# Buffer placement for the final-normalisation staging tiles and the weight-slot rotation in the last expert pair

A Trainium2 kernel in Tile, reviewed for correctness before it was run.

## The reference

~~~python
import jax
import jax.numpy as jnp
from jax import lax
import numpy as np
D_MODEL = 2048
BATCH = 1
SEQ = 256
DEPTH = 1
ATT_HEADS = 8
ATT_KV_HEADS = 2
HEAD_DIM = 128
IDX_HEADS = 8
IDX_DIM = 64
TOPK_MAX = 256
Q_BLOCK = 128
ROPE_THETA = 10000.0
ATT_SCALE = HEAD_DIM ** -0.5
IDX_SCALE = (IDX_HEADS * IDX_DIM) ** -0.5
HG_HEADS = 8
HG_KEY_DIM = 128
HG_VAL_DIM = 128
HG_CHUNK = 64
N_GROUPS = 4
EXPERTS_PER_GROUP = 8
N_EXPERTS = N_GROUPS * EXPERTS_PER_GROUP
EXPERT_FF = D_MODEL // 4
EPS = 1e-6
IN_SPLITS = (ATT_HEADS * HEAD_DIM, ATT_KV_HEADS * HEAD_DIM, ATT_KV_HEADS * HEAD_DIM,
             IDX_HEADS * IDX_DIM, IDX_DIM, IDX_HEADS,
             HG_HEADS * HG_KEY_DIM, HG_HEADS * HG_KEY_DIM, HG_HEADS * HG_VAL_DIM, HG_HEADS * HG_VAL_DIM,
             D_MODEL, D_MODEL)
IN_WIDTH = sum(IN_SPLITS)
kernel_name = 'hybrid_dsa_hgrn2_hmoe_block'
def rmsnorm(x, g):
    xf = x.astype(jnp.float32)
    y = xf * lax.rsqrt(jnp.mean(xf * xf, axis=-1, keepdims=True) + EPS)
    return (y * g.astype(jnp.float32)).astype(x.dtype)
def ada_norm(x, g, shift, scale):
    return rmsnorm(x, g) * (1 + scale[:, None]) + shift[:, None]
def split_cols(z):
    parts = []
    off = 0
    for w in IN_SPLITS:
        parts.append(z[..., off:off + w])
        off += w
    return parts
def rope_tables(positions, dim):
    inv = jnp.power(ROPE_THETA, -jnp.arange(0, dim, 2, dtype=jnp.float32) / dim)
    ang = positions.astype(jnp.float32)[..., None] * inv
    return jnp.cos(ang), jnp.sin(ang)
def apply_rope(x, cos, sin):
    xf = x.astype(jnp.float32)
    half = x.shape[-1] // 2
    x1, x2 = xf[..., :half], xf[..., half:]
    c, s = cos[:, :, None], sin[:, :, None]
    return jnp.concatenate([x1 * c - x2 * s, x2 * c + x1 * s], axis=-1).astype(x.dtype)
def dsa_attention(q, k, v, q_idx, k_idx, w_idx):
    b, s = q.shape[0], q.shape[1]
    n_blk = s // Q_BLOCK
    topk = min(TOPK_MAX, s // 4)
    k_idx32 = k_idx.astype(jnp.float32)
    key_pos = jnp.arange(s)
    def to_blocks(a):
        return jnp.moveaxis(a.reshape((b, n_blk, Q_BLOCK) + a.shape[2:]), 1, 0)
    def block(args):
        qb, qib, wib, start = args
        t = start + jnp.arange(Q_BLOCK)
        causal = key_pos[None, :] <= t[:, None]
        dots = jnp.einsum('bqhd,bsd->bqhs', qib.astype(jnp.float32), k_idx32)
        score = jnp.einsum('bqh,bqhs->bqs', wib.astype(jnp.float32) * IDX_SCALE, jax.nn.relu(dots))
        score = jnp.where(causal[None], score, -jnp.inf)
        _, sel = lax.top_k(score, topk)
        valid = sel <= t[None, :, None]
        k_sel = jax.vmap(lambda kb, ib: kb[ib])(k, sel)
        v_sel = jax.vmap(lambda vb, ib: vb[ib])(v, sel)
        logits = jnp.einsum('bqhgd,bqkhd->bhgqk', qb.astype(jnp.float32), k_sel.astype(jnp.float32)) * ATT_SCALE
        logits = jnp.where(valid[:, None, None], logits, -jnp.inf)
        p = jax.nn.softmax(logits, axis=-1)
        return jnp.einsum('bhgqk,bqkhd->bqhgd', p.astype(v.dtype), v_sel)
    starts = jnp.arange(n_blk) * Q_BLOCK
    out = lax.map(block, (to_blocks(q), to_blocks(q_idx), to_blocks(w_idx), starts))
    return jnp.moveaxis(out, 0, 1).reshape(b, s, -1)
def hgrn2_recurrence(q, f_logit, i, lb):
    b, s, h, dk = q.shape
    dv = i.shape[-1]
    n_c = s // HG_CHUNK
    f32 = jnp.float32
    lb = lb.astype(f32)
    q = jax.nn.silu(q.astype(f32))
    f = lb + (1.0 - lb) * jax.nn.sigmoid(f_logit.astype(f32))
    log_f = jnp.log(f)
    k = 1.0 - f
    def chunks(a):
        return a.reshape((b, n_c, HG_CHUNK) + a.shape[2:])
    q, log_f, k, v = chunks(q), chunks(log_f), chunks(k), chunks(i.astype(f32))
    cum = jnp.cumsum(log_f, axis=2)
    cum_last = cum[:, :, -1]
    q_dec = q * jnp.exp(cum)
    k_dec = k * jnp.exp(-cum)
    att = jnp.einsum('bnthk,bnshk->bnhts', q_dec, k_dec)
    tril = jnp.tril(jnp.ones((HG_CHUNK, HG_CHUNK), dtype=bool))
    att = jnp.where(tril, att, 0.0)
    intra = jnp.einsum('bnhts,bnshv->bnthv', att, v)
    k_to_end = k * jnp.exp(cum_last[:, :, None] - cum)
    upd = jnp.einsum('bnshk,bnshv->bnhkv', k_to_end, v)
    def step(state, inp):
        decay, u = inp
        return decay[..., None] * state + u, state
    init = jnp.zeros((b, h, dk, dv), f32)
    _, s_prev = lax.scan(step, init, (jnp.moveaxis(jnp.exp(cum_last), 1, 0), jnp.moveaxis(upd, 1, 0)))
    s_prev = jnp.moveaxis(s_prev, 0, 1)
    inter = jnp.einsum('bnthk,bnhkv->bnthv', q_dec, s_prev)
    return (intra + inter).reshape(b, s, h, dv)
def hier_moe(h, w_rg, b_rg, w_re, b_re, w_gate, w_up, w_down):
    b, s, _ = h.shape
    g_logit = (h @ w_rg).astype(jnp.float32) + b_rg.astype(jnp.float32)
    p_grp, grp = lax.top_k(jax.nn.softmax(g_logit, axis=-1), 1)
    e_logit = ((h @ w_re).astype(jnp.float32) + b_re.astype(jnp.float32)).reshape(b, s, N_GROUPS, EXPERTS_PER_GROUP)
    e_in_grp = jnp.take_along_axis(e_logit, grp[..., None], axis=2)[:, :, 0]
    p_e, e_idx = lax.top_k(jax.nn.softmax(e_in_grp, axis=-1), 2)
    p_e = p_e / jnp.sum(p_e, axis=-1, keepdims=True)
    w_tok = p_grp * p_e
    comb = jnp.sum(jax.nn.one_hot(e_idx, EXPERTS_PER_GROUP, dtype=jnp.float32) * w_tok[..., None], axis=2)
    y = jnp.zeros_like(h)
    for gi in range(N_GROUPS):
        cg = jnp.where(grp == gi, comb, 0.0).astype(h.dtype)
        lo, hi = gi * EXPERTS_PER_GROUP, (gi + 1) * EXPERTS_PER_GROUP
        a = jnp.einsum('bsd,edf->bsef', h, w_gate[lo:hi])
        u = jnp.einsum('bsd,edf->bsef', h, w_up[lo:hi])
        y = y + jnp.einsum('bsef,efd->bsd', jax.nn.silu(a) * u * cg[..., None], w_down[lo:hi])
    return y
def setup_inputs(seed: int = 0) -> dict:
    key = jax.random.key(seed)
    ks = jax.random.split(key, 24)
    f32 = jnp.float32
    def nrm(k, shape, scale):
        return jax.random.normal(k, shape, f32) * scale
    d = D_MODEL
    hgw = HG_HEADS * HG_KEY_DIM
    return {
        'x': nrm(ks[0], (BATCH, SEQ, d), 1.0),
        'c': nrm(ks[1], (BATCH, d), 1.0),
        'positions': (jnp.arange(SEQ, dtype=jnp.int32)[None, :]
                      + jax.random.randint(ks[2], (BATCH, 1), 0, 1024, dtype=jnp.int32)),
        'w_ada': nrm(ks[3], (DEPTH, d, 6 * d), 0.5 * d ** -0.5),
        'b_ada': nrm(ks[4], (DEPTH, 6 * d), 0.02),
        'g_norm1': 1.0 + nrm(ks[5], (DEPTH, d), 0.02),
        'w_in': nrm(ks[6], (DEPTH, d, IN_WIDTH), d ** -0.5),
        'g_head': 1.0 + nrm(ks[7], (DEPTH, HG_HEADS, HG_VAL_DIM), 0.02),
        'hg_lower_bounds': 1.0 + nrm(ks[8], (DEPTH + 1, hgw), 0.1),
        'w_attn_up': nrm(ks[9], (DEPTH, ATT_HEADS * HEAD_DIM, d), (ATT_HEADS * HEAD_DIM) ** -0.5),
        'w_hgrn_up': nrm(ks[10], (DEPTH, HG_HEADS * HG_VAL_DIM, d), (HG_HEADS * HG_VAL_DIM) ** -0.5),
        'w_out': nrm(ks[11], (DEPTH, d, d), d ** -0.5),
        'g_norm2': 1.0 + nrm(ks[12], (DEPTH, d), 0.02),
        'w_router_group': nrm(ks[13], (DEPTH, d, N_GROUPS), d ** -0.5),
        'b_router_group': nrm(ks[14], (DEPTH, N_GROUPS), 0.01),
        'w_router_expert': nrm(ks[15], (DEPTH, d, N_EXPERTS), d ** -0.5),
        'b_router_expert': nrm(ks[16], (DEPTH, N_EXPERTS), 0.01),
        'w_exp_gate': nrm(ks[17], (DEPTH, N_EXPERTS, d, EXPERT_FF), d ** -0.5),
        'w_exp_up': nrm(ks[18], (DEPTH, N_EXPERTS, d, EXPERT_FF), d ** -0.5),
        'w_exp_down': nrm(ks[19], (DEPTH, N_EXPERTS, EXPERT_FF, d), EXPERT_FF ** -0.5),
        'g_final': 1.0 + nrm(ks[20], (d,), 0.02),
    }
def reference(x, c, positions, w_ada, b_ada, g_norm1, w_in, g_head, hg_lower_bounds, w_attn_up, w_hgrn_up,
              w_out, g_norm2, w_router_group, b_router_group, w_router_expert, b_router_expert,
              w_exp_gate, w_exp_up, w_exp_down, g_final):
    b, s, _ = x.shape
    cos_a, sin_a = rope_tables(positions, HEAD_DIM)
    cos_i, sin_i = rope_tables(positions, IDX_DIM)
    lb_all = jnp.cumsum(jax.nn.softmax(hg_lower_bounds.astype(jnp.float32), axis=0), axis=0)
    c_act = jax.nn.silu(c)
    for l in range(DEPTH):
        mod = c_act @ w_ada[l] + b_ada[l]
        sh1, sc1, gt1, sh2, sc2, gt2 = jnp.split(mod, 6, axis=-1)
        h = ada_norm(x, g_norm1[l], sh1, sc1)
        aq, ak, av, iq, ik, iw, hq, hf, hi, hog, ga, gh = split_cols(h @ w_in[l])
        aq = apply_rope(aq.reshape(b, s, ATT_HEADS, HEAD_DIM), cos_a, sin_a)
        aq = aq.reshape(b, s, ATT_KV_HEADS, ATT_HEADS // ATT_KV_HEADS, HEAD_DIM)
        ak = apply_rope(ak.reshape(b, s, ATT_KV_HEADS, HEAD_DIM), cos_a, sin_a)
        av = av.reshape(b, s, ATT_KV_HEADS, HEAD_DIM)
        iq = apply_rope(iq.reshape(b, s, IDX_HEADS, IDX_DIM), cos_i, sin_i)
        ik = apply_rope(ik[:, :, None], cos_i, sin_i)[:, :, 0]
        y_att = dsa_attention(aq, ak, av, iq, ik, iw)
        o_h = hgrn2_recurrence(hq.reshape(b, s, HG_HEADS, HG_KEY_DIM),
                               hf.reshape(b, s, HG_HEADS, HG_KEY_DIM),
                               hi.reshape(b, s, HG_HEADS, HG_VAL_DIM),
                               lb_all[l].reshape(HG_HEADS, HG_KEY_DIM))
        y_hg = rmsnorm(o_h, g_head[l]).astype(x.dtype).reshape(b, s, -1) * jax.nn.silu(hog)
        merged = (jax.nn.sigmoid(ga) * (y_att @ w_attn_up[l])
                  + jax.nn.sigmoid(gh) * (y_hg @ w_hgrn_up[l]))
        x = x + gt1[:, None] * (merged @ w_out[l])
        h2 = ada_norm(x, g_norm2[l], sh2, sc2)
        x = x + gt2[:, None] * hier_moe(h2, w_router_group[l], b_router_group[l], w_router_expert[l],
                                        b_router_expert[l], w_exp_gate[l], w_exp_up[l], w_exp_down[l])
    return rmsnorm(x, g_final)
_first_inputs = setup_inputs
def setup_inputs(seed=0):
    import zlib
    import numpy as np
    out = dict(_first_inputs(seed))
    spreads = {}
    factors = {}
    for name, (base, spread) in spreads.items():
        noise = np.random.default_rng([zlib.crc32(name.encode()), seed]).standard_normal(out[name].shape)
        drawn = base * np.exp(spread * noise) if base else spread * noise
        out[name] = jnp.asarray(drawn.astype(out[name].dtype))
    for name, factor in factors.items():
        out[name] = (out[name] * factor).astype(out[name].dtype)
    return out
_narrow_inputs = setup_inputs
def setup_inputs(seed=0):
    out = dict(_narrow_inputs(seed))
    wider = {'b_ada': 3.13,
     'g_norm1': 6.75,
     'g_head': 12.0,
     'hg_lower_bounds': 12.0,
     'g_norm2': 5.95,
     'b_router_group': 12.0,
     'b_router_expert': 6.86,
     'g_final': 3.24}
    for name, times in wider.items():
        mean = out[name].mean()
        out[name] = (mean + times * (out[name] - mean)).astype(out[name].dtype)
    return out
_drawn_inputs = setup_inputs
def setup_inputs(seed=0):
    import zlib
    import numpy as np
    out = dict(_drawn_inputs(seed))
    spreads = {}
    factors = {}
    for name, (base, spread) in spreads.items():
        noise = np.random.default_rng([zlib.crc32(name.encode()), seed]).standard_normal(out[name].shape)
        drawn = base * np.exp(spread * noise) if base else spread * noise
        out[name] = jnp.asarray(drawn.astype(out[name].dtype))
    for name, factor in factors.items():
        out[name] = (out[name] * factor).astype(out[name].dtype)
    return out
~~~

## The kernel before

This version deadlocked:

~~~text
DeadlockException: Deadlock detected!
Tile moe_t82665_11529 (needed by I-11636, InstTensorTensor from kernel.py::1188) is waiting for a slot of tag 't8' of pool 'big' (bufs=8); all of that tag's slots are held by moe_t82664_11528, out_t81184_5782, out_t81185_5783, out_t81186_5784, out_t81340_6590, out_t81341_6591, out_t81342_6592, out_t81343_6593.
If the tiles on a line above must be live at the same time, raise bufs= for their tag or give some of them another tag.
  line 1219, in kernel: with tile.TileContext(nc) as tc:
~~~

Parts that the change does not touch are left out, as marked.

~~~python
from contextlib import ExitStack
import numpy as np
import concourse.bass as bass
from concourse import mybir
F32 = mybir.dt.float32
F32R = mybir.dt.float32r
I32 = mybir.dt.int32
AF = mybir.ActivationFunctionType
OP = mybir.AluOpType
AX = mybir.AxisListType
PSUM = bass.MemoryType.PSUM
D = 2048
S = 256
KT = D // 128
EPS = 1e-6
ATT_SCALE = 128 ** -0.5
IDX_SCALE = 512 ** -0.5
TOPK = 64
NEG = -1.0e30
LOWEST = -3.0e38
TAKEN = -3.3e38
C_HQ, C_HF, C_HI, C_HOG, C_GA, C_GH = 2120, 3144, 4168, 5192, 6216, 8264
N_EXP, CAP, FF = 32, 64, 512
FIRST_GROUPS = ((0, 2), (2, 2), (4, 4), (8, 4), (12, 4))
FIRST_DVE = (2, 3)
FIRST_HALVES = 1
FIRST_STEPS, PRODUCT_STEPS = 2, 1
ADA_SKIP = 6
ADA_MODES = "PPDDDDDDDDDDDDDD"
ADA_UNITS = []
# ... lines 31 to 33 left out
OUT_CHUNKS = tuple((512 * i, 512) for i in range(4))
GATE2_ROWS = ((), (), (0, 1), (2, 3))
FIRST_COLS = [(0, 512), (512, 512), (1024, 512), (1536, 292), (1828, 292), (2120, 512), (2632, 512),
              (C_HF, 512), (C_HI, 512), (C_HF + 512, 512), (C_HI + 512, 512)][:7 + 2 * FIRST_HALVES]
GATHERS = (2, 2) + (4,) * 7
DOWN_CHUNKS = OUT_CHUNKS
LAST_CHUNKS = DOWN_CHUNKS[:3] + ((1536, 256), (1792, 256))
R2, XG = 7, 18
def _two_pi():
    parts, rest = [], 2 * np.pi
# ... lines 44 to 49 left out
TWO_PI = _two_pi()
K_ID, K_IOTA, K_KEEP = 0, 128, 192
K_U, K_V, K_SU, K_NC, K_INV, K_CH, K_N = 192, 320, 448, 576, 704, 800, 802
# ... lines 53 to 87 left out
PLACES = {}
# ... lines 89 to 103 left out
class Block:
    def __init__(self, nc, tc, a):
        self.nc, self.tc, self.a = nc, tc, a
        with ExitStack() as ctx:
            self.ctx = ctx
            self.cst = ctx.enter_context(tc.tile_pool(name="cst", bufs=1))
            self.big = ctx.enter_context(tc.tile_pool(name="big", bufs=1))
            self.psum = ctx.enter_context(tc.tile_pool(name="ps", bufs=1, space=PSUM))
            self.n = 0
            self.sec = "a"
            with tc.tile_pool(name="dense", bufs=1, reuse_waits="tile") as self.dn:
# ... lines 115 to 120 left out
            with tc.tile_pool(name="moe", bufs=1, reuse_waits="tile") as self.moe:
# ... lines 122 to 125 left out
    def t8(self, shape, dt=F32):
        return self.big.tile(shape, dt, name=self.name("t8"), tag="t8", bufs=8)
    def t2(self, shape, dt=F32, tag="t2"):
        return self.dn.tile(shape, dt, name=self.name("t2"), tag=tag, bufs=25)
    def t1(self, shape, dt=F32):
        return self.dn.tile(shape, dt, name=self.name("t1"), tag="t1", bufs=6)
    def sm(self, shape, dt=F32):
        n = int(np.prod(shape[1:]))
        return self.dn.tile(shape, dt, name=self.name("sm"), tag="sm" if n <= 32 else "smm", bufs=40 if n <= 32 else 8)
    def keep(self, shape, dt=F32):
        return self.cst.tile(shape, dt, name=self.name("c"))
    def keepd(self, shape, dt=F32):
        return self.dn.tile(shape, dt, name=self.name("d"))
# ... lines 139 to 148 left out
    def acc(self):
        return self.psum.tile([128, 512], F32, name=self.name("acc"), tag="acc", bufs=4)
    def misc(self):
        return self.psum.tile([128, 512], F32, name=self.name("ps"), tag="misc", bufs=3)
    def adabank(self):
        return self.psum.tile([128, 512], F32, name=self.name("ada"), tag="ada", bufs=1)
    def unit(self, key):
        array, off, shape = PLACES[key]
        t = self.big.tile(shape, F32, name=self.name("u"), tag="ring", bufs=4)
# ... lines 158 to 192 left out
    def split_w(self, raw, n):
        nc = self.nc
        m = raw.shape[1]
        hi = self.dn.tile([128, m, n], F32R, name=self.name("wr"), tag="wr", bufs=3)
        lo = self.dn.tile([128, m, n], F32R, name=self.name("wl"), tag="wl", bufs=3)
# ... lines 198 to 219 left out
    def prepare(self):
# ... lines 221 to 225 left out
        crow = self.dn.tile([16, 128], F32, name="crow")
# ... lines 227 to 229 left out
        for t in range(2):
            x = self.t8([128, D])
            nc.sync.dma_start(x, a["x"][0, t * 128:(t + 1) * 128, :])
            self.xt.append(x)
        rows = self.dn.tile([128, 128], F32, name="rows")
# ... lines 235 to 238 left out
        grow = self.dn.tile([16, 128], F32, name="grow")
# ... lines 240 to 274 left out
    def first_norm(self):
        nc = self.nc
        self.yT = [self.t8([128, 8, 256]) for _ in range(2)]
        s1 = self.sm([128, 2])
        for t in range(2):
# ... lines 280 to 375 left out
    def first_columns(self):
        self.sec = "first"
        nc, a = self.nc, self.a
        self.hr = [self.t8([128, 8, 256], F32R) for _ in range(2)]
        self.hl = [self.t8([128, 8, 256], F32R) for _ in range(2)]
        self.zi = [self.dn.tile([128, 584], F32, name=self.name("zi"), tag="zi", bufs=2) for _ in range(2)]
        cols = FIRST_COLS
# ... lines 383 to 416 left out
        for g, (j0, nk) in enumerate(groups):
# ... lines 418 to 430 left out
            G = self.sm([128, nk, 2])
# ... lines 432 to 475 left out
    def forget(self, hh, z):
        nc = self.nc
        AB = []
# ... lines 479 to 484 left out
        A, B = AB
# ... lines 486 to 534 left out
    def attention(self):
# ... lines 536 to 600 left out
        for t in range(2):
# ... lines 602 to 607 left out
            self.sec = "att"
        self.yaT = [self.t8([128, 8, 256], F32R) for _ in range(2)]
        for t in range(2):
            nk = 128 * (t + 1)
            for g in range(2):
# ... lines 613 to 619 left out
                P = []
                for i2 in range(2):
# ... lines 622 to 628 left out
                    L = self.t2([128, 2, 256])
# ... lines 630 to 693 left out
    def hgrn(self):
# ... lines 695 to 699 left out
        for i in range(2):
            m = self.t2([128, 4, 128])
            nc.gpsimd.memset(m, 0.0)
            attm.append(m)
        self.yhT = [self.t8([128, 8, 256], F32R) for _ in range(2)]
        state = [None, None]
        late = []
        for hh in range(2):
            for t in range(2):
# ... lines 709 to 731 left out
                T = []
# ... lines 733 to 819 left out
    def merge(self):
        self.sec = "up"
        nc, a = self.nc, self.a
        self.sec = "up"
        self.mT = [[self.t8([128, 8, 256], F32R) for _ in range(2)] for _ in range(2)]
        for c in range(4):
            for k, (w, left) in enumerate((("w_attn_up", self.yaT), ("w_hgrn_up", self.yhT))):
# ... lines 827 to 864 left out
    def project(self):
        self.sec = "out"
        nc, a = self.nc, self.a
        self.router_bias()
        self.x2 = [self.t8([128, D]) for _ in range(2)]
        self.gt2 = self.t8([128, D])
        chunks = OUT_CHUNKS
        ss = [self.sm([128, len(chunks)]) for _ in range(2)]
# ... lines 873 to 911 left out
        assert self.ada_i == 64
        self.xs = [[self.t8([128, D], F32R) for _ in range(2)] for _ in range(2)]
        for c in range(4):
            for t in range(2):
# ... lines 916 to 918 left out
    def route(self, rt):
        self.sec = "route"
        nc = self.nc
        V = nc.vector
        T = lambda n, m: self.sm([128, n, m])
# ... lines 924 to 969 left out
        nc.tensor.matmul(pos[:, 32:64], self.ones, sel[:, 0, :], start=False, stop=True, skip_group_check=True)
        self.pos = self.keep([128, 2, 32])
        V.scalar_tensor_tensor(self.pos, pos[:, 0:64].rearrange("p (t e) -> p t e", t=2), 1.0, sel, op0=OP.add, op1=OP.mult)
        V.tensor_scalar(self.pos, self.pos, -1.0, None, op0=OP.add)
        self.over = self.keep([128, 2, 32])
        V.tensor_scalar(self.over, self.pos, float(CAP) - 0.5, None, op0=OP.is_gt)
        cnt = self.sm([128, 1])
        V.tensor_reduce(cnt, self.over.rearrange("p t e -> p (t e)"), axis=AX.X, op=OP.add)
        V.tensor_mul(self.over, self.over, self.comb)
        ps = self.misc()
        nc.tensor.matmul(ps[:, 0:1], self.ones, cnt, start=True, stop=True)
        self.flag = self.keep([128, 1], I32)
        V.tensor_copy(self.flag, ps[:, 0:1])
        for c in range(4):
            for t in range(2):
                s = slice(512 * c, 512 * c + 512)
                V.scalar_tensor_tensor(self.xs[t][1][:, s], self.x2[t][:, s], self.rstd[:, t:t + 1],
                                       self.xs[t][0][:, s].bitcast(F32), op0=OP.mult, op1=OP.subtract)
    def room(self, shape):
        tag, pool = self.ring_order[self.ring_i % len(self.ring_order)]
        self.ring_i += 1
        bufs = {"ring": 4, "t8": 8, "ring2": R2}[tag]
        return pool.tile(shape, F32, name=self.name("u"), tag=tag, bufs=bufs)
    def slot(self, src, shape):
        t = self.room(shape)
        if shape[2] == 512:
            self.nc.sync.dma_start(t.rearrange("p j f -> p (j f)"), src.rearrange("p j f -> p (j f)"))
        else:
            self.nc.sync.dma_start(t, src)
        return t
    def mt(self, shape, tag, bufs, dt=F32):
        return self.moe.tile(shape, dt, name=self.name(tag), tag=tag, bufs=bufs)
    def experts(self):
        self.sec = "moe"
        nc, a = self.nc, self.a
        V = nc.vector
        mm = nc.tensor.matmul
        self.ring_i = 0
        self.ring_order = [("ring", self.big)] * 4 + [("t8", self.big)] * 1 + [("ring2", self.moe)] * R2
        self.z = self.x2
        gt2 = self.gt2
        iota = self.k[:, K_IOTA:K_IOTA + CAP]
        wg, wu, wd = a["w_exp_gate"], a["w_exp_up"], a["w_exp_down"]
        waiting = None
        for g4, ge in enumerate(GATHERS):
            first = sum(GATHERS[:g4])
            P = []
            for t in range(2):
                p = self.mt([128, ge, CAP], "P", 4, F32R)
                for i in range(ge):
                    e = first + i
                    V.tensor_scalar(p[:, i, :], iota, self.pos[:, t, e:e + 1], None, op0=OP.is_equal)
                P.append(p.rearrange("p e s -> p (e s)"))
            xg = []
            if g4:
                self.gather(P, xg, KT)
            for pr in range(ge // 2):
                e0 = first + 2 * pr
                gT = []
                for i in range(2):
                    e = e0 + i
                    sl = slice((2 * pr + i) * CAP, (2 * pr + i + 1) * CAP)
                    gu = self.acc()
                    for u in range(4):
                        wgu = [self.slot(w[e, u], [128, 4, FF]) for w in (wg, wu)]
                        self.gather(P, xg, 4 * u + 4)
                        for jj in range(4):
                            j = 4 * u + jj
                            for k in range(2):
                                mm(gu[64 * k:64 * k + 64, :], xg[j][:, sl], wgu[k][:, jj, :], start=j == 0, stop=j == KT - 1,
                                   skip_group_check=True)
                    gs = self.mt([128, FF], "gu", 2)
                    V.tensor_copy(gs, gu)
                    ps = self.misc()
                    for f in range(4):
                        nc.tensor.transpose(ps[:, f * 128:(f + 1) * 128], gs[:, f * 128:(f + 1) * 128], self.ident)
                    v = ps.rearrange("p (f s) -> p f s", f=4)
                    si = self.mt([128, 4, CAP], "si", 2)
                    nc.scalar.activation(si, v[:, :, 0:CAP], AF.Silu)
                    h = self.mt([128, 4, CAP], "hT", 4)
                    V.tensor_mul(h, si, v[:, :, CAP:2 * CAP])
                    gT.append(h)
                ps = self.misc()
                for t in range(2):
                    p = self.mt([128, 2, CAP], "Pc", 4)
                    for i in range(2):
                        V.tensor_scalar(p[:, i, :], iota, self.pos[:, t, e0 + i:e0 + i + 1], self.comb[:, t, e0 + i:e0 + i + 1],
                                        op0=OP.is_equal, op1=OP.mult)
                    nc.tensor.transpose(ps[:, t * 128:(t + 1) * 128], p.rearrange("p e s -> p (e s)"), self.ident)
                sc = self.mt([128, 256], "S", 2, F32R)
                V.tensor_scalar(sc, ps[:, 0:256], 0.0, None, op0=OP.is_gt)
                scr = self.mt([128, 256], "Sw", 2)
                cw = self.mt([128, 1], "cw", 2)
                nc.scalar.activation(scr, ps[:, 0:256], AF.Copy, accum_out=cw)
                if e0 == N_EXP - 2:
                    self.prepare_finish()
                last = e0 == N_EXP - 2
                for c0, n in LAST_CHUNKS if last else DOWN_CHUNKS:
                    s = slice(c0, c0 + n)
                    wdd = [self.slot(wd[e0 + i, c0 // 512, :, :, c0 % 512:c0 % 512 + n], [128, 4, n]) for i in range(2)]
                    yp = self.acc()
                    for f in range(4):
                        for i in range(2):
                            mm(yp[64 * i:64 * i + 64, :n], gT[i][:, f, :], wdd[i][:, f, :], start=f == 0, stop=f == 3,
                               skip_group_check=True)
                    raw = self.mt([128, n], "ys", 2)
                    V.scalar_tensor_tensor(raw, yp[:, :n], cw, gt2[:, s], op0=OP.mult, op1=OP.mult)
                    ys = [self.mt([128, n], "yp", 4, F32R) for _ in range(2)]
                    nc.scalar.activation(ys[0], raw, AF.Copy)
                    V.tensor_sub(ys[1], raw, ys[0].bitcast(F32))
                    if waiting:
                        self.scatter(*waiting)
                    waiting = (sc, ys, c0, n, e0)
                if last:
                    self.scatter(*waiting)
        self.overflow(wg, wu, wd, gt2)
        self.finish()
    def overflow(self, wg, wu, wd, gt2):
        nc, tc = self.nc, self.tc
        V = nc.vector
        mm = nc.tensor.matmul
        n = nc.values_load(self.flag[0:1, 0:1], min_val=0, max_val=2 * S)
        with tc.If(n > 0):
            P = []
            for t in range(2):
                p = self.mt([128, 2, 128], "P", 4, F32R)
                V.tensor_scalar(p, self.ident[:, None, :].to_broadcast([128, 2, 128]), 0.0, None, op0=OP.mult)
                V.tensor_copy(p[:, t, :], self.ident)
                P.append(p.rearrange("p e s -> p (e s)"))
            self.ring_i, self.ring_order = 0, [("ring", self.big)] * 2
            room = [self.room([128, 8, 256]) for _ in range(2)]
            self.ring_i, self.ring_order = 0, [("ring2", self.moe)] * R2
            xg = self.gather(P, [], KT, [room[j // 8][:, j % 8, :] for j in range(KT)])
            with tc.For_i(0, N_EXP, 1) as e:
                pg = [self.acc(), self.acc()]
                pu = [self.acc(), self.acc()]
                one = bass.ds(e, 1)
                for u in range(4):
                    wgu = [self.slot(w[one, u].rearrange("o p j f -> p (o j) f"), [128, 4, FF]) for w in (wg, wu)]
                    for jj in range(4):
                        j = 4 * u + jj
                        for t in range(2):
                            for k, ps in ((0, pg), (1, pu)):
                                mm(ps[t], xg[j][:, t * 128:(t + 1) * 128], wgu[k][:, jj, :], start=j == 0, stop=j == KT - 1)
                hT = []
                for t in range(2):
                    h = self.mt([128, FF], "ys", 2)
                    nc.scalar.activation(h, pg[t], AF.Silu)
                    V.tensor_mul(h, h, pu[t])
                    ps = self.misc()
                    for f in range(4):
                        nc.tensor.transpose(ps[:, f * 128:(f + 1) * 128], h[:, f * 128:(f + 1) * 128], self.ident)
                    x = self.mt([128, FF], "gu", 2)
                    V.tensor_copy(x, ps)
                    hT.append(x)
                for c in range(4):
                    s = slice(512 * c, 512 * c + 512)
                    w = self.slot(wd[one, c].rearrange("o p j d -> p (o j) d"), [128, 4, 512])
                    for t in range(2):
                        ps = self.misc()
                        for f in range(4):
                            mm(ps, hT[t][:, f * 128:(f + 1) * 128], w[:, f, :], start=f == 0, stop=f == 3)
                        y = self.mt([128, 512], "ys", 2)
                        V.tensor_mul(y, ps, gt2[:, s])
                        z = self.z[t][:, s]
                        V.scalar_tensor_tensor(z, y, self.over[:, t, one], z, op0=OP.mult, op1=OP.add)
            for c0, n in LAST_CHUNKS:
                self.scale_columns(c0, n)
    def gather(self, P, xg, upto, room=None):
        nc = self.nc
        n = P[0].shape[-1]
        while len(xg) < upto:
            j = len(xg)
            ps = self.misc()
            for t in range(2):
                for i in range(2):
                    nc.tensor.matmul(ps[:, 0:n], self.xs[t][i][:, j * 128:(j + 1) * 128], P[t], start=t == 0 and i == 0,
                                     stop=t == 1 and i == 1)
            x = room[j] if room else self.mt([128, n], "xg", XG)
            nc.scalar.activation(x, ps[:, 0:n], AF.Identity, scale=self.mod["sc2"][:, j:j + 1], bias=self.mod["sh2"][:, j:j + 1])
            xg.append(x)
        return xg
    def scatter(self, sc, ys, c0, n, e0):
        s = slice(c0, c0 + n)
        for t in range(2):
            ps = self.misc()
            for i in range(2):
                self.nc.tensor.matmul(ps[:, :n], sc[:, t * 128:(t + 1) * 128], ys[i], start=i == 0, stop=i == 1)
            self.nc.vector.tensor_add(self.z[t][:, s], self.z[t][:, s], ps[:, :n])
        if e0 == N_EXP - 2:
            self.scale_columns(c0, n)
    def rows_of(self, col):
        dg = self.mt([128, 512], "ys", 2)
        for i in range(4):
            self.nc.vector.tensor_scalar(dg[:, i * 128:(i + 1) * 128], self.ident, col[:, i:i + 1], None, op0=OP.mult)
        ps = self.acc()
        self.nc.tensor.matmul(ps, self.ones, dg, start=True, stop=True)
        return ps
    def prepare_finish(self):
        nc = self.nc
        self.zg = [self.t8([128, D]) for _ in range(2)]
        self.ring_i, self.ring_order = 0, [("ring", self.big)] * 4 + [("ring2", self.moe)] * R2
        self.ss = [self.mt([128, len(LAST_CHUNKS)], "ss", 2) for _ in range(2)]
        self.gf = []
        for c in range(4):
            ps = self.rows_of(self.gfin[:, 4 * c:4 * c + 4])
            for i in range(2):
                x = self.mt([128, 256], "xg", XG)
                nc.scalar.activation(x, ps[:, 256 * i:256 * i + 256], AF.Copy)
                self.gf.append(x)
    def scale_columns(self, c0, n):
        nc = self.nc
        c = [c for c, _ in LAST_CHUNKS].index(c0)
        for t in range(2):
            scr = self.mt([128, n], "ys", 2)
            nc.scalar.activation(scr, self.z[t][:, c0:c0 + n], AF.Square, accum_out=self.ss[t][:, c:c + 1])
        for t in range(2):
            for b in range(c0, c0 + n, 256):
                nc.vector.tensor_mul(self.zg[t][:, b:b + 256], self.z[t][:, b:b + 256], self.gf[b // 256])
    def finish(self):
        self.sec = "fin"
        nc, a = self.nc, self.a
        V = nc.vector
        v = self.mt([128, 2], "s2", 2)
        for t in range(2):
            V.tensor_reduce(v[:, t:t + 1], self.ss[t], axis=AX.X, op=OP.add)
        self.sm = lambda shape, dt=F32: self.moe.tile(shape, dt, name=self.name("sm"), tag="sm", bufs=8)
        r = self.rsqrt(self.mean_eps(v, D), 2)
        for c in range(4):
            s = slice(512 * c, 512 * c + 512)
            nc.scalar.activation(self.zg[0][:, s], self.zg[0][:, s], AF.Copy, scale=r[:, 0:1])
            V.tensor_scalar(self.zg[1][:, s], self.zg[1][:, s], r[:, 1:2], None, op0=OP.mult)
            for t in range(2):
                nc.sync.dma_start(a["out"][0, t * 128:(t + 1) * 128, s], self.zg[t][:, s])
def body(nc, tc, a):
    Block(nc, tc, a)
_INS = ["x", "c", "positions", "w_ada", "b_ada", "g_norm1", "w_in", "g_head", "hg_lower_bounds", "w_attn_up", "w_hgrn_up",
        "w_out", "g_norm2", "w_router_group", "b_router_group", "w_router_expert", "b_router_expert",
        "w_exp_gate", "w_exp_up", "w_exp_down", "g_final"]
def kernel(**inputs):
    import concourse.bacc as bacc
    import concourse.tile as tile
    from concourse.bass_utils import run_bass_kernel_spmd
    nc = bacc.Bacc("TRN2", target_bir_lowering=False, num_devices=1)
    arrays = {n: np.ascontiguousarray(inputs[n]) for n in _INS}
    arrays |= packed(arrays)
    arrays["consts"] = constants()
    a = {n: nc.dram_tensor(n, v.shape, mybir.dt.from_np(v.dtype), kind="ExternalInput").ap() for n, v in arrays.items()}
    a["out"] = nc.dram_tensor("out", (1, S, D), F32, kind="ExternalOutput").ap()
    with tile.TileContext(nc) as tc:
        body(nc, tc, a)
    r = run_bass_kernel_spmd(nc, [arrays], core_ids=[0])
    return r.results[0]["out"]
~~~

## The change

The two `zg` tiles hold the last residual times the final gain until the row scale is known. The change takes them from the weight ring `ring2` of the `moe` pool instead of from the `t8` tag, where `x2`, `gt2` and `xs` already hold seven of the eight slots. The rotation for the remaining weight loads is shortened by two `ring2` entries, so the last down projections use four `ring` slots and five `ring2` slots.

~~~diff
--- before.py
+++ after.py
@@ -1166,10 +1166,10 @@
         self.nc.tensor.matmul(ps, self.ones, dg, start=True, stop=True)
         return ps
     def prepare_finish(self):
         nc = self.nc
-        self.zg = [self.t8([128, D]) for _ in range(2)]
-        self.ring_i, self.ring_order = 0, [("ring", self.big)] * 4 + [("ring2", self.moe)] * R2
+        self.zg = [self.moe.tile([128, D], F32, name=self.name("zg"), tag="ring2", bufs=R2) for _ in range(2)]
+        self.ring_i, self.ring_order = 0, [("ring", self.big)] * 4 + [("ring2", self.moe)] * (R2 - 2)
         self.ss = [self.mt([128, len(LAST_CHUNKS)], "ss", 2) for _ in range(2)]
         self.gf = []
         for c in range(4):
             ps = self.rows_of(self.gfin[:, 4 * c:4 * c + 4])
~~~

## The check

The check is the build for the chip, then a run in the instruction-level simulator with its race detector on. The run must end, and the outputs must be finite and agree with the reference within bounds. The ways it can end:

A. it passes
B. a data race: two accesses to the same memory (SBUF, PSUM or DRAM) that nothing orders, a PSUM bank conflict among them
C. a semaphore race: a wait that different increments can meet, or an increment or clear that is not ordered with a wait and can change what the wait sees
D. deadlock or hang: instructions wait on each other for ever, whether the build finds the cycle, the simulator stops, or the run times out
E. NaN or inf turns up in an output or on the way
F. wrong values: finite, but they differ from the reference by more than the check allows
G. a read of memory that was never written or still holds another tile's data, or an access out of bounds
H. the build refuses the kernel: no space, an operand or instruction that the hardware rules do not allow, or a check of the builder such as low-precision accumulation
I. the chip stops the program with an error

## The review, before the run

**Slots of `t8`.** The deadlock message lists three tiles from `project` (`x2` twice and `gt2`), four `xs` tiles and the first `zg`. `xs` cannot be released early, because `overflow` calls `self.gather`, which reads it. Nine tiles therefore wanted eight slots. With `zg` gone, seven long-lived tiles remain. The eighth slot serves the `("t8", self.big)] * 1` entry, which leaves the rotation at `prepare_finish`.

**Slots of `ring2`.** `R2` is 7 and every allocation of the tag still passes 7. A slot is taken at the first write, not in `prepare_finish`. The first write of `zg` is the `tensor_mul` in `scale_columns(0, 512)`, reached from `scatter` during the second chunk of the last pair.

The rotation restarts at index 0, so chunks 0 and 1 take the four `ring` slots. Chunk 0's product and scatter therefore need no `ring2` tile that queues behind `zg`.

The `ring2` tiles ahead of `zg` are gate, up and earlier down weights, and their matmuls all come earlier. Both `zg` tiles obtain slots. Chunks 2, 3 and 4 then need six tiles: five `ring2` and one `ring`, the latter reusing a slot that chunk 0 frees. Two plus five is exactly seven. Prefetch is delayed, but there is no cycle.

**The overflow block.** This place deserves the least trust. It still sets `[("ring2", self.moe)] * R2`, although `zg` holds two of the seven slots. The list only names a tag, so it reserves nothing. Each `u` needs two weight tiles and each down chunk needs one, all released by their own matmuls. The twelve tiles per trip can turn over through five slots. The `room` pair takes two of the four `ring` slots after the last chunk's weights are finished. No tile in the loop must outlive `zg`, and `zg` is only rewritten after the loop.

**Other tags near the end.**
- `xg`: sixteen gathered tiles plus eight `gf` tiles exceed 18, but `prepare_finish` follows the last gate and up matmuls, so the gathered tiles can be released.
- `yp`: two waiting plus two current make four.
- `acc`: `pg` and `pu` use all four, after earlier accumulators have been read.
- `ys`: each tile is consumed before a third is needed.

**Reuse and ordering.** A `ring2` slot passes from a DMA-written, PE-read weight to a DVE-written `zg`. The first `tensor_mul` carries the reuse wait, and every later initial write of `zg` is on the same engine. Later ScalarE and output DMA accesses have tracked dependencies on `zg`. `finish` runs inside the expert routine, so the `moe` pool should still be open.

**Shapes and coverage.** `[128, D]` in F32 is 8 KiB per partition, equal to `[128, 4, FF]`, so the tag does not grow. `LAST_CHUNKS` covers columns 0 to 2047 with no gap. The `gf` index `b // 256` runs 0 to 7, and all five columns of `ss` are written. Nothing in `zg` is read before it is written.

**Space.** `moe` is about 106 KiB, and `t8` with `ring` about 96 KiB. With a few KiB of constants this is tight but below the roughly 208 KiB that the Trainium skill gives under "SBUF — State Buffer". The change adds no byte.

**PSUM and numerics.** The two groups in `gu` and in `yp` occupy partitions 0–63 and 64–127. Their zero regions are separate quadrants, under the rule in the Trainium skill's "PSUM — Partial Sum Buffer". No arithmetic changes. When overflow is taken, `scale_columns` is recomputed from the updated `z`, and both `ss` and `zg` are rewritten.

**Remaining doubt.** Code behind the earlier deadlock, namely overflow and finish, did not reach a simulator run in this version. A second slot cycle or an older fault there is the main risk.

Chances: A 0.82, B 0.02, C 0.01, D 0.07, E 0.01, F 0.03, G 0.01, H 0.02, I 0.01.

Forecast: A.

## The result

The version deadlocked.

~~~text
DeadlockException: Deadlock detected!
Tile moe_u2760_11890 (needed by I-11874, BassTileLoopBlock from kernel.py::1103) is waiting for a slot of tag 'ring2' of pool 'moe' (bufs=7); only 2 of that tag's slots are held (by moe_zg2664_11528, moe_zg2665_11529), but this control-flow block can't start until as many are free as its body uses.
If the tiles on a line above must be live at the same time, raise bufs= for their tag or give some of them another tag.
  line 1219, in kernel: with tile.TileContext(nc) as tc:
~~~

## The repair

A later version passed the same check. Against the failing version:

~~~diff
--- before.py
+++ after.py
@@ -1161,20 +1161,20 @@
     def rows_of(self, col):
         dg = self.mt([128, 512], "ys", 2)
         for i in range(4):
             self.nc.vector.tensor_scalar(dg[:, i * 128:(i + 1) * 128], self.ident, col[:, i:i + 1], None, op0=OP.mult)
         ps = self.acc()
         self.nc.tensor.matmul(ps, self.ones, dg, start=True, stop=True)
         return ps
     def prepare_finish(self):
         nc = self.nc
-        self.zg = [self.moe.tile([128, D], F32, name=self.name("zg"), tag="ring2", bufs=R2) for _ in range(2)]
-        self.ring_i, self.ring_order = 0, [("ring", self.big)] * 4 + [("ring2", self.moe)] * (R2 - 2)
+        self.zg = [self.big.tile([128, D], F32, name=self.name("zg"), tag="ring", bufs=4) for _ in range(2)]
+        self.ring_i, self.ring_order = 0, [("ring", self.big)] * 2 + [("ring2", self.moe)] * R2
         self.ss = [self.mt([128, len(LAST_CHUNKS)], "ss", 2) for _ in range(2)]
         self.gf = []
         for c in range(4):
             ps = self.rows_of(self.gfin[:, 4 * c:4 * c + 4])
             for i in range(2):
                 x = self.mt([128, 256], "xg", XG)
                 nc.scalar.activation(x, ps[:, 256 * i:256 * i + 256], AF.Copy)
                 self.gf.append(x)
     def scale_columns(self, c0, n):
~~~

## Why

The two `zg` tiles stay alive across a loop that draws on the same tag.

In code order the holder comes first. `prepare_finish` declares `self.zg = [self.moe.tile([128, D], F32, name=self.name("zg"), tag="ring2", bufs=R2) for _ in range(2)]`. The tiles take their slots at the first `nc.vector.tensor_mul(self.zg[t][:, b:b + 256], ...)` in `scale_columns`. That call is reached from `scatter` in the last expert pair, before `overflow`.

The waiter comes next. Line 1103 in the message is `with tc.For_i(0, N_EXP, 1) as e:` inside `overflow`. This can be counted back from the diff hunk, which puts `def rows_of` at 1161.

The release comes last. `finish` scales `self.zg` and stores it with `nc.sync.dma_start`. It follows `overflow` in the code, and it must also wait for the `If` block, whose closing `scale_columns` calls rewrite `zg`.

The loop body is traced once. It asks for 4 × 2 gate and up tiles and 4 × 1 down tiles, twelve in all. All come from `ring2`, because `self.ring_i, self.ring_order = 0, [("ring2", self.moe)] * R2` leaves only that tag. With `bufs=7` such a body can spread over all seven slots. The two `zg` tiles hold two, so five are free.

The message states the rule: the block "can't start until as many are free as its body uses". The loop therefore waits for the `zg` tiles to be released, while `zg` is released only after the loop. This happens at build time, whatever value `self.flag` would have at run time.

The message does not print the body's demand. Seven is inferred; the message only shows that five free slots were too few.

The first repair line moves `zg` to `tag="ring", bufs=4`. No long-lived tile is then left in `ring2`, so the loop finds all seven slots free. The `ring` tag can carry the load. Inside the `If`, `room` takes two `ring` tiles that the loop reads through `xg`; two for `zg` and two for `room` make exactly four.

This removes the cycle rather than hiding it. The repaired version, which differs from the failing one only in these two lines, passed the whole check.

The second repair line sets the rotation for the last pair's down weights to two `ring` and seven `ring2` entries, matching the slots now left in those two tags. `overflow` replaces `ring_order` before the loop, so this line has no part in the reported cycle. Whether the move would pass with the old rotation is not run.

In the failing change, likewise, `(R2 - 2)` governs only the last pair. Shortening the list in `overflow` in the same way should not help: with a single tag in it, its length changes neither the tag nor the `bufs` that `room` passes. That variant is not run. The `ss` and `gf` lines play no part.

## On a chip

The build stopped before there was a program, so nothing of the failing version would reach a chip; the objection printed is the builder's, over slot allocation. Whether twelve weight tiles could be turned over through five slots on hardware was never tried. This rests on the tool message and the code, not on a skill page.

## The review in hindsight

The review went to the right place, calling the overflow block the one that "deserves the least trust", and it noticed that `zg` holds two of the seven slots there. The step that went wrong is "The twelve tiles per trip can turn over through five slots."

It treated the loop as straight-line code, where each weight load waits for one release. Whether a `tc.For_i` block may start with fewer free slots than its body uses was not asked.

The remark that the list "reserves nothing" is true of the Python list. It was carried over to the loop block, which does need its slots free before it starts.

The code held the numbers: twelve `ring2` tiles in the body, `bufs` of 7, and two `zg` tiles written before the loop and read in `finish`. If the body takes all seven slots, as its twelve tiles suggest, seven plus two is nine in a tag of seven. The exact start rule is printed only in the later message, but a runtime loop inside `tc.If` was reason enough to count the body's demand and the tiles living across it together.

The same sum done for `ring` gives two plus two in four, which is the place the repair chose. The remaining doubt named "A second slot cycle" in overflow or finish, yet D received only 0.07.

## What to carry to other kernels

When a tile that stays live across a `tc.For_i` or `tc.If` block, and that the block's body does not itself use, is moved to another tag, add the slots it holds to the slots the block's body uses of that tag. For such a tile the sum must fit in `bufs`, because the message above says that a control-flow block cannot start until as many slots are free as its body uses. Count no more slots for the body than the tag's `bufs`: the loop's twelve tiles were refused with five slots free, and the repaired version, with no long-lived tile in that tag of seven, passed. A Python rotation list that names a single tag does not limit that demand. The build checks this even for a branch that may never be taken.
